# A change to a kernel

A Trainium2 kernel in Tile. Each change is traced through the code before it is run; then its result is given, and at the end why.

## The inputs

From the reference program:

~~~python
D_MODEL = 1024
BATCH = 1
SEQ = 512
DEPTH = 2
DA_HEADS = 4
DA_QK_DIM = 64
DA_V_DIM = 2 * DA_QK_DIM
DA_WIDTH = DA_HEADS * DA_V_DIM
Q_BLOCK = 128
HG_HEADS = 4
HG_K = 128
HG_V = 128
HG_KW = HG_HEADS * HG_K
HG_WIDTH = HG_HEADS * HG_V
HG_CHUNK = 64
SG_GROUPS = 8
SG_CHUNK = 128
SG_WIDTH = D_MODEL
SG_GROUP_DIM = SG_WIDTH // SG_GROUPS
REL_BUCKETS = 32
REL_MAX_DIST = 128
D_FF = -(-8 * D_MODEL // (3 * 256)) * 256
N_EVEN = (DEPTH + 1) // 2
N_ODD = DEPTH // 2
EVEN_SPLITS = (DA_WIDTH, DA_WIDTH, DA_WIDTH, HG_KW, HG_KW, HG_KW, HG_WIDTH, HG_WIDTH)
EVEN_IN = sum(EVEN_SPLITS)
ODD_IN = 2 * SG_WIDTH
EPS = 1e-6
kernel_name = 'hybrid_diffattn_hgrn2_sgu_encoder'
_drawn_inputs = setup_inputs
def setup_inputs(seed: int = 0) -> dict:
    key = jax.random.key(seed)
    ks = jax.random.split(key, 22)
    def nrm(k, shape, scale):
        return jax.random.normal(k, shape, jnp.float32) * scale
    return {
        'x': nrm(ks[0], (BATCH, SEQ, D_MODEL), 1.0),
        'rel_bias': nrm(ks[1], (REL_BUCKETS, DA_HEADS), 0.5),
        'norm_mix': 1.0 + nrm(ks[2], (DEPTH, D_MODEL), 0.02),
        'norm_ffn': 1.0 + nrm(ks[3], (DEPTH, D_MODEL), 0.02),
        'norm_final': 1.0 + nrm(ks[4], (D_MODEL,), 0.02),
        'w_in_even': nrm(ks[5], (N_EVEN, D_MODEL, EVEN_IN), D_MODEL ** -0.5),
        'w_out_even': nrm(ks[6], (N_EVEN, DA_WIDTH + HG_WIDTH, D_MODEL), (DA_WIDTH + HG_WIDTH) ** -0.5),
        'lambda_q1': nrm(ks[7], (N_EVEN, DA_QK_DIM), 0.1),
        'lambda_k1': nrm(ks[8], (N_EVEN, DA_QK_DIM), 0.1),
        'lambda_q2': nrm(ks[9], (N_EVEN, DA_QK_DIM), 0.1),
        'lambda_k2': nrm(ks[10], (N_EVEN, DA_QK_DIM), 0.1),
        'da_subln': 1.0 + nrm(ks[11], (N_EVEN, DA_V_DIM), 0.02),
        'hg_lb_fwd': nrm(ks[12], (N_EVEN, HG_KW), 0.1),
        'hg_lb_bwd': nrm(ks[13], (N_EVEN, HG_KW), 0.1),
        'hg_norm': 1.0 + nrm(ks[14], (N_EVEN, HG_V), 0.02),
        'w_in_odd': nrm(ks[15], (N_ODD, D_MODEL, ODD_IN), D_MODEL ** -0.5),
        'sg_norm': 1.0 + nrm(ks[16], (N_ODD, SG_WIDTH), 0.02),
        'sg_w': nrm(ks[17], (N_ODD, SG_GROUPS, SG_CHUNK, SG_CHUNK), SG_CHUNK ** -0.5),
        'sg_b': 1.0 + nrm(ks[18], (N_ODD, SG_GROUPS, SG_CHUNK), 0.1),
        'w_out_odd': nrm(ks[19], (N_ODD, SG_WIDTH, D_MODEL), SG_WIDTH ** -0.5),
        'w_ffn_in': nrm(ks[20], (DEPTH, D_MODEL, 2 * D_FF), D_MODEL ** -0.5),
        'w_ffn_out': nrm(ks[21], (DEPTH, D_FF, D_MODEL), D_FF ** -0.5),
    }
def setup_inputs(seed=0):
    import zlib
    import numpy as np
    out = dict(_drawn_inputs(seed))
    spreads = {}
    factors = {'norm_ffn': 3.325,
     'norm_final': 23.544,
     'lambda_q2': 6.661,
     'lambda_k2': 8.0,
     'da_subln': 4.415,
     'hg_norm': 6.483,
     'sg_norm': 106.75,
     'lambda_q1': 64.0,
     'lambda_k1': 64.0,
     'sg_b': 21.487}
    for name, (base, spread) in spreads.items():
        noise = np.random.default_rng([zlib.crc32(name.encode()), seed]).standard_normal(out[name].shape)
        drawn = base * np.exp(spread * noise) if base else spread * noise
        out[name] = __import__('jax').numpy.asarray(drawn.astype(out[name].dtype))
    for name, factor in factors.items():
        out[name] = (out[name] * factor).astype(out[name].dtype)
    return out
~~~

## The kernel

This version passes the check below. Lines that stand in the diff are not repeated here, as marked.

~~~python
# ... lines 1 to 3 stand in the diff
from concourse import mybir
from concourse.masks import make_identity
from concourse._compat import with_exitstack
F32 = mybir.dt.float32
F32R = mybir.dt.float32r
U8 = mybir.dt.uint8
AF = mybir.ActivationFunctionType
ALU = mybir.AluOpType
P = 128
S = 512
D = 1024
KC = D // P
NF = 2816 // P
# ... lines 17 to 23 stand in the diff
    tc: tile.TileContext,
    xT: bass.AP,
    we: bass.AP,
    wev: bass.AP,
    woe: bass.AP,
    wo: bass.AP,
    wov: bass.AP,
    woo: bass.AP,
    wfi: bass.AP,
    wfo: bass.AP,
    cols: bass.AP,
    lams: bass.AP,
    rel_bias: bass.AP,
    sgn: bass.AP,
    sgw: bass.AP,
    sgb: bass.AP,
    onehot: bass.AP,
    masks: bass.AP,
    out: bass.AP,
):
# ... lines 44 to 51 stand in the diff
    aux = ctx.enter_context(tc.tile_pool(name="aux", bufs=4, space=bass.MemoryType.PSUM))
# ... lines 53 to 58 stand in the diff
        return sp.tile(list(shape), dt, name=name)
    def pacc(name):
        return acc.tile([P, S], F32, tag="acc", name=name)
    def paux(name):
        return aux.tile([P, S], F32, tag="aux", name=name)
    def f32(ap):
# ... lines 65 to 72 stand in the diff
    plan += [wev[0, i] for i in range(4)]
# ... lines 74 to 92 stand in the diff
        src = plan[i]
        n = src.shape[-1]
        state["next"] += 1
        raw = wp.tile([P, D], F32, tag="raw", name=f"raw{i}")
        nc.sync.dma_start(raw[:, :n], src)
        hi = wp.tile([P, D], F32R, tag="whi", name=f"whi{i}")
        lo = wp.tile([P, D], F32R, tag="wlo", name=f"wlo{i}")
        A.copy(hi[:, :n], raw[:, :n])
        V.tensor_tensor(lo[:, :n], raw[:, :n], f32(hi)[:, :n], ALU.subtract)
        ready.append((hi, lo))
# ... lines 103 to 151 stand in the diff
                dg[:, i].rearrange("p (b c) -> p b c", b=NB),
                ident.rearrange("p (b c) -> p b c", b=1).broadcast_to([P, NB, P]),
# ... lines 154 to 167 stand in the diff
            xp = big(f"x_{self.name}{k}", F32R)
            A.activation(xp[:, 0], h, AF.Copy, scale=g)
            V.scalar_tensor_tensor(out=xp[:, 1], in0=h, scalar=g, in1=f32(xp)[:, 0],
                                   op0=ALU.mult, op1=ALU.subtract)
            self.xs.append(xp)
            self.square(h)
# ... lines 174 to 189 stand in the diff
    make_identity(nc, ident)
    ones = cst.tile([P, 1], F32, name="ones")
    G.memset(ones, 1.0)
    mhalf = cst.tile([P, NB], F32, name="mhalf")
# ... lines 194 to 208 stand in the diff
    G.tensor_copy(maskt, maskf)
    lb = cst.tile([P, 8], F32, name="lb")
    om = cst.tile([P, 8], F32, name="om")
    lraw = colt[:, 42:50]
    le = small("le", (P, 8))
    V.tensor_tensor(le, lraw, lraw, ALU.subtract)
    A.activation(le, le, AF.Exp)
    lr = small("lr", (P, 8))
    V.reciprocal(lr, le)
    V.tensor_tensor(le, le, lr, ALU.mult)
    V.tensor_tensor(lb, le, le, ALU.subtract)
    V.tensor_scalar(om, lb, -1.0, 1.0, ALU.mult, ALU.add)
    lt = tmp("lt", shape=(P, 256))
    nc.sync.dma_start(lt, lams.partition_broadcast(P))
    lprod = tmp("lprod", shape=(P, 128))
    lsum = small("lsum", (P, 2))
    for i in range(2):
        V.tensor_tensor_reduce(lprod[:, i * 64:i * 64 + 64], lt[:, i * 128:i * 128 + 64],
                               lt[:, i * 128 + 64:i * 128 + 128], 1.0, 0.0, ALU.mult, ALU.add,
                               lsum[:, i:i + 1])
    lexp = small("lexp", (P, 2))
    A.activation(lexp, lsum, AF.Exp)
    nlam = cst.tile([P, 1], F32, name="nlam")
    V.tensor_tensor(nlam, lexp[:, 1:2], lexp[:, 0:1], ALU.subtract)
    V.tensor_scalar(nlam, nlam, -0.2, 0.0, ALU.add, ALU.add)
# ... lines 234 to 407 stand in the diff
            mn = small("mn", (P, 2))
# ... lines 409 to 422 stand in the diff
            G.tensor_scalar(es[0], es[0], rs[:, 0:1], 0.0, ALU.mult, ALU.add)
            pr = tmp(f"pr{i}_{h}")
# ... lines 425 to 549 stand in the diff
        d = len(fin)
        n4.square(h)
        c = colt[:, 4 * KC + d:4 * KC + d + 1]
# ... lines 553 to 559 stand in the diff
        nc.sync.dma_start(out[d], fin[d])
def kernel(**inputs):
    import numpy as np
    import concourse.bacc as bacc
    from concourse.bass_utils import run_bass_kernel_spmd
    g = {k: np.asarray(v) for k, v in inputs.items()}
    def tiles(w):
        k, c = w.shape
        return np.ascontiguousarray(
            w.reshape(k // P, P, c // P, P).transpose(2, 1, 0, 3).reshape(c // P, P, k))
    def rows(w):
        return w.reshape(4, 2, P, S).transpose(0, 2, 1, 3).reshape(4, P, 2 * S)
    def col(v):
        return v.reshape(-1, P).T
    wie = g["w_in_even"][0]
    wio = g["w_in_odd"][0]
    cols = np.concatenate(
        [col(g["norm_mix"][0]), col(g["norm_ffn"][0]), col(g["norm_mix"][1]), col(g["norm_ffn"][1]),
         col(g["norm_final"]), col(g["da_subln"][0]), col(g["hg_norm"][0]), col(g["hg_lb_fwd"][0]),
         col(g["hg_lb_bwd"][0])], axis=1)
    lams = np.concatenate([g["lambda_q1"][0], g["lambda_k1"][0], g["lambda_q2"][0], g["lambda_k2"][0]])
    rel = np.arange(D) - (S - 1)
    n = np.abs(rel)
    edges = np.array([12, 16, 23, 32, 46, 64, 91])
# ... lines 584 to 590 stand in the diff
        "we": tiles(wie),
        "wev": np.stack([rows(wie[:, 1024:1536]), rows(wie[:, 3072:3584])]),
        "woe": tiles(g["w_out_even"][0]),
        "wo": tiles(wio[:, :D]),
        "wov": np.stack([rows(wio[:, D:D + S]), rows(wio[:, D + S:])]),
        "woo": tiles(g["w_out_odd"][0]),
        "wfi": np.stack([tiles(w) for w in g["w_ffn_in"]]),
        "wfo": np.stack([tiles(w) for w in g["w_ffn_out"]]),
        "cols": cols,
        "lams": lams,
        "rel_bias": g["rel_bias"],
        "sgn": g["sg_norm"][0],
        "sgw": g["sg_w"][0].transpose(2, 0, 1).reshape(P, D),
        "sgb": g["sg_b"][0].reshape(D),
        "onehot": onehot,
        "masks": masks,
    }
    arrays = {k: np.ascontiguousarray(v) for k, v in arrays.items()}
    nc = bacc.Bacc("TRN2", target_bir_lowering=False, num_devices=1)
    args = [nc.dram_tensor(k, v.shape, mybir.dt.from_np(v.dtype), kind="ExternalInput").ap()
            for k, v in arrays.items()]
    args.append(nc.dram_tensor("outT", (KC, P, S), F32, kind="ExternalOutput").ap())
    with tile.TileContext(nc) as tc:
        encoder_kernel(tc, *args)
    r = run_bass_kernel_spmd(nc, [arrays], core_ids=[0])
    o = r.results[0]["outT"]
    return np.ascontiguousarray(o.reshape(D, S).T).reshape(1, S, D)
~~~

## The check

Each version is built for the chip and then run in the instruction-level simulator with its race detector on. The run must end, and the outputs must be finite and agree with the reference within bounds. A version can fail by a data race, a semaphore race, a deadlock, NaN or inf, wrong values, a read of memory that it has not written, or a refusal by the build. The simulator fills memory that was never written with NaN and refuses most reads of bytes that still belong to an earlier tile. Tile gives a tile its slot at its first write; tiles of one tag take their slots in the order in which the code first writes them, while other ready work may be reordered; a deadlock over slots is found when the kernel is built. The race detector takes semaphore waits and drains, with what follows from them, as order. Queue order serves between TensorE's matmuls and transposes, except in the row-tile case below; on another engine it does not order a compute instruction's write after an earlier compute instruction's read, whatever the distance. It also counts as data races, when nothing orders them, two engines on one PSUM bank and 32-partition quadrant, reads included; two matmuls from different row tiles of one tiling mode into one bank and quadrant; and two Pool instructions in which different Q7 cores both read or both write the same 16 partitions, the cores being counted from each operand's start partition. A wait on an engine's compute instruction covers its earlier compute instructions. Most reads of SBUF or PSUM bytes last written under another tensor's name are refused, padding included.

## Change 1, to the kernel above

~~~diff
--- before.py
+++ after.py
@@ -1,3 +1,4 @@
+from collections import deque
 from contextlib import ExitStack
 import concourse.bass as bass
 import concourse.tile as tile
@@ -17,7 +18,48 @@
 NB = S // P
 EPS = 1e-6
 LOOKAHEAD = 3
-LEVELS = (1, 2, 4, 8, 16, 32, 64, 128, 256)
+N8 = 8
+LEVELS = (1, 2, 4, 8, 16, 32, 64)
+class Flow:
+    def __init__(self):
+        self.t = 0.0
+        self.fill = deque()
+        self.tasks = []
+        self.after = deque()
+    def spend(self, us):
+        self.t += us
+    def task(self, gen, wait=0.0):
+        self.tasks.append([self.t + wait, gen])
+    def when(self, cond, fn):
+        self.after.append((cond, fn))
+        self.settle()
+    def settle(self):
+        while self.after and self.after[0][0]():
+            self.after.popleft()[1]()
+    def advance(self, entry):
+        try:
+            w = next(entry[1])
+            entry[0] = self.t + w
+        except StopIteration:
+            self.tasks.remove(entry)
+        self.settle()
+    def run(self):
+        blocked = None
+        while self.fill or self.tasks:
+            due = [e for e in self.tasks if e[0] <= self.t]
+            if due:
+                self.advance(due[0])
+                continue
+            if self.fill and (blocked is None or blocked()):
+                try:
+                    blocked = next(self.fill[0])
+                except StopIteration:
+                    self.fill.popleft()
+                    blocked = None
+                continue
+            assert self.tasks
+            self.t = min(e[0] for e in self.tasks)
+        assert not self.after
 @with_exitstack
 def encoder_kernel(
     ctx: ExitStack,
@@ -44,8 +86,9 @@
     nc = tc.nc
     cst = ctx.enter_context(tc.tile_pool(name="cst", bufs=1))
     wp = ctx.enter_context(tc.tile_pool(name="wp", bufs=3))
-    bp = ctx.enter_context(tc.tile_pool(name="bp", bufs=34))
-    tp = ctx.enter_context(tc.tile_pool(name="tp", bufs=12))
+    bp = ctx.enter_context(tc.tile_pool(name="bp", bufs=18))
+    hp = ctx.enter_context(tc.tile_pool(name="hp", bufs=N8))
+    tp = ctx.enter_context(tc.tile_pool(name="tp", bufs=11))
     sp = ctx.enter_context(tc.tile_pool(name="sp", bufs=6))
     dp = ctx.enter_context(tc.tile_pool(name="dp", bufs=1, space=bass.MemoryType.DRAM))
     acc = ctx.enter_context(tc.tile_pool(name="acc", bufs=4, space=bass.MemoryType.PSUM))
@@ -53,6 +96,8 @@
     V, A, G, T = nc.vector, nc.scalar, nc.gpsimd, nc.tensor
     def big(name, dt=F32, shape=(P, 2, S)):
         return bp.tile(list(shape), dt, tag="big", name=name)
+    def huge(name, dt):
+        return hp.tile([P, 4, S], dt, tag="huge", name=name)
     def tmp(name, dt=F32, shape=(P, S)):
         return tp.tile(list(shape), dt, tag="tmp", name=name)
     def small(name, shape, dt=F32):
@@ -65,8 +110,17 @@
         return ap.bitcast(F32)
     def blk(ap, b):
         return ap[:, b * P:(b + 1) * P]
-    plan = []
-    plan += [we[m] for m in (12, 16, 20, 13, 17, 21)]
+    flow = Flow()
+    def mm(ps, lhsT, rhs, start, stop):
+        n = 1
+        for d in rhs.shape[1:]:
+            n *= d
+        if rhs.dtype == F32R:
+            flow.spend(0.216 * n / S)
+        else:
+            flow.spend(max(0.1, 0.218 * n / P))
+        T.matmul(ps, lhsT=lhsT, rhs=rhs, start=start, stop=stop)
+    plan = [we[m] for m in (12, 16, 20, 13, 17, 21)]
     plan += [wev[1, i] for i in range(4)]
     plan += [we[m] for m in (14, 18, 22, 15, 19, 23)]
     plan += [we[m] for m in (0, 4, 1, 5)]
@@ -74,19 +128,20 @@
     plan += [we[m] for m in (2, 6, 3, 7)]
     plan += [we[m] for m in (28, 29, 30, 31)]
     plan += [woe[m] for m in range(KC)]
+    pieces = ((0, 8), (8, 16), (16, NF))
     def ffn_plan(l):
         r = []
         for m in range(NF):
             r += [wfi[l, m], wfi[l, NF + m]]
         for d in range(KC):
-            r += [wfo[l, d, :, k0 * P:k1 * P] for k0, k1 in ((0, 8), (8, 16), (16, NF))]
+            r += [wfo[l, d, :, k0 * P:k1 * P] for k0, k1 in pieces]
         return r
     plan += ffn_plan(0)
     plan += [wov[h, i] for h in range(2) for i in range(4)]
     plan += [wo[m] for m in range(KC)]
     plan += [woo[m] for m in range(KC)]
     plan += ffn_plan(1)
-    ready = []
+    ready = deque()
     state = {"next": 0}
     def emit_weight():
         i = state["next"]
@@ -103,49 +158,59 @@
     def weight():
         while len(ready) <= LOOKAHEAD and state["next"] < len(plan):
             emit_weight()
-        return ready.pop(0)
-    def mm3(ps, wt, k, xp, start, stop):
+        return ready.popleft()
+    def steps(ps, wt, k, xp, start, stop):
         hi, lo = wt
-        T.matmul(ps, lhsT=blk(hi, k), rhs=xp[:, 0], start=start, stop=False)
-        T.matmul(ps, lhsT=blk(hi, k), rhs=xp[:, 1], start=False, stop=False)
-        T.matmul(ps, lhsT=blk(lo, k), rhs=xp[:, 0], start=False, stop=stop)
-    def project(xs, name):
+        mm(ps, blk(hi, k), xp[:, 0], start, False)
+        yield
+        mm(ps, blk(hi, k), xp[:, 1], False, False)
+        yield
+        mm(ps, blk(lo, k), xp[:, 0], False, stop)
+        yield
+    def always():
+        return True
+    def project(norm, name, done, cond=always):
         wt = weight()
         ps = pacc(name)
         for k in range(KC):
-            mm3(ps, wt, k, xs[k], k == 0, k == KC - 1)
-        return ps
-    def project_natural(xs, name):
+            while len(norm.xs) <= k:
+                yield lambda: len(norm.xs) > k
+            yield from steps(ps, wt, k, norm.xs[k], k == 0, k == KC - 1)
+        flow.when(cond, lambda: done(ps))
+    def project_natural(norm, name, done, cond=always):
         ps = [pacc(f"{name}{t}") for t in range(NB)]
         for i in range(4):
             hi, lo = weight()
             for j in range(2):
                 k = 2 * i + j
+                while len(norm.xs) <= k:
+                    yield lambda: len(norm.xs) > k
                 wh = hi[:, j * S:(j + 1) * S]
                 wl = lo[:, j * S:(j + 1) * S]
                 for t in range(NB):
-                    xh, xl = blk(xs[k][:, 0], t), blk(xs[k][:, 1], t)
-                    T.matmul(ps[t], lhsT=xh, rhs=wh, start=k == 0, stop=False)
-                    T.matmul(ps[t], lhsT=xh, rhs=wl, start=False, stop=False)
-                    T.matmul(ps[t], lhsT=xl, rhs=wh, start=False, stop=k == KC - 1)
-        return ps
+                    xh, xl = blk(norm.xs[k][:, 0], t), blk(norm.xs[k][:, 1], t)
+                    mm(ps[t], xh, wh, k == 0, False)
+                    yield
+                    mm(ps[t], xh, wl, False, False)
+                    yield
+                    mm(ps[t], xl, wh, False, k == KC - 1)
+                    yield
+        flow.when(cond, lambda: done(ps))
     def split(pair, src):
         A.copy(pair[:, 0], src)
         V.tensor_tensor(pair[:, 1], src, f32(pair)[:, 0], ALU.subtract)
-    def rstat(sq, n, name):
+    def rstat(sqs, n, name):
         ps = paux(f"st_{name}")
         for t in range(NB):
-            T.matmul(ps[:, t:t + 1], lhsT=blk(sq, t), rhs=ones, start=True, stop=True)
+            for i, sq in enumerate(sqs):
+                mm(ps[:, t:t + 1], blk(sq, t), ones, i == 0, i == len(sqs) - 1)
         ms = small("ms", (P, NB))
         V.tensor_scalar(ms, ps[:, 0:NB], 1.0 / n, EPS, ALU.mult, ALU.add)
         r = small("rr", (P, NB))
         G.tensor_tensor(r, ms, mhalf, ALU.pow)
-        return r
-    def spread(r, name):
         rp = small("rp", (P, 2, NB), F32R)
         V.tensor_copy(rp[:, 0], r)
         V.tensor_tensor(rp[:, 1], r, f32(rp)[:, 0], ALU.subtract)
-        ps = paux(f"sp_{name}")
         dg = big(f"dg_{name}", F32R)
         for i in range(2):
             V.tensor_tensor(
@@ -154,14 +219,22 @@
                 f32(rp)[:, i].rearrange("p (b c) -> p b c", c=1).broadcast_to([P, NB, P]),
                 ALU.mult,
             )
-            T.matmul(ps, lhsT=onesr, rhs=dg[:, i], start=i == 0, stop=i == 1)
+        return r, dg
+    def spread(dg, name):
+        ps = paux(f"sp_{name}")
+        for i in range(2):
+            mm(ps, onesr, dg[:, i], i == 0, i == 1)
         return ps
+    rp = ctx.enter_context(tc.tile_pool(name="rp", bufs=2))
     class Norm:
         def __init__(self, gain, name):
             self.gain = gain
             self.name = name
             self.xs = []
             self.sq = None
+            self.n = 0
+            self.R = None
+            self.col = None
         def add(self, h):
             k = len(self.xs)
             g = colt[:, self.gain * KC + k:self.gain * KC + k + 1]
@@ -174,16 +247,21 @@
         def square(self, h):
             sq = tmp(f"sq_{self.name}")
             A.square(sq, h)
+            self.n += 1
             if self.sq is None:
                 self.sq = sq
+            elif self.n < KC:
+                G.tensor_tensor(self.sq, self.sq, sq, ALU.add)
             else:
-                G.tensor_tensor(self.sq, self.sq, sq, ALU.add)
-        def finish(self):
-            self.col = rstat(self.sq, D, self.name)
-            ps = spread(self.col, self.name)
+                flow.task(self.finish(sq), 2.5)
+        def finish(self, sq):
+            self.col, dg = rstat([self.sq, sq], D, self.name)
+            yield 4.0
+            ps = spread(dg, self.name)
             self.R = rp.tile([P, S], F32, tag="R", name=f"R_{self.name}")
             A.copy(self.R, ps)
-    rp = ctx.enter_context(tc.tile_pool(name="rp", bufs=2))
+        def ok(self):
+            return self.R is not None
     colt = cst.tile([P, 50], F32, name="colt")
     nc.sync.dma_start(colt, cols)
     ident = cst.tile([P, P], F32, name="ident")
@@ -194,15 +272,14 @@
     G.memset(mhalf, -0.5)
     onesr = cst.tile([P, P], F32R, name="onesr")
     V.tensor_copy(onesr, ones.broadcast_to([P, P]))
-    norm = Norm(0, "m0")
-    xin = []
+    n0 = Norm(0, "m0")
     for j in range(KC // 2):
         xt = big(f"xin{j}")
         nc.sync.dma_start(xt, xT[j])
         if j == 0:
             emit_weight()
         for i in range(2):
-            norm.add(xt[:, i])
+            n0.add(xt[:, i])
     maskt = cst.tile([P, 7, P], U8, name="maskt")
     maskf = big("maskf", shape=(P, 7, P))
     nc.sync.dma_start(maskf, masks)
@@ -234,174 +311,181 @@
     subln = cst.tile([P, 1], F32, name="subln")
     V.tensor_scalar(subln, colt[:, 40:41], 0.8, 0.0, ALU.mult, ALU.add)
     hgn = colt[:, 41:42]
-    oht = big("oht", shape=(P, D))
-    nc.sync.dma_start(oht[0:32], onehot)
-    rbt = small("rbt", (32, 4))
-    nc.sync.dma_start(rbt, rel_bias)
-    ut = big("ut", shape=(P, D))
-    for i in range(2):
-        ps = paux(f"u{i}")
-        T.matmul(ps[0:4], lhsT=rbt, rhs=oht[0:32, i * S:(i + 1) * S], start=True, stop=True)
-        V.tensor_copy(ut[0:4, i * S:(i + 1) * S], ps[0:4])
-    ud = dp.tile([4, D], F32, name="ud")
-    nc.sync.dma_start(ud, ut[0:4])
     um = dp.tile([4, P, D], F32, name="um")
-    nc.sync.dma_start(um, bass.AP(ud.tensor, ud.offset, [[D, 4], [0, P], [1, D]]))
-    norm.finish()
-    xs, R = norm.xs, norm.R
-    def gla_scores(h):
-        raws = []
-        for n in ("q", "zf", "zb"):
-            ps = project(xs, f"{n}{h}")
-            t = tmp(f"{n}r{h}")
-            V.tensor_tensor(t, ps, R, ALU.mult)
-            raws.append(t)
+    def bias_table():
+        oht = big("oht", shape=(P, D))
+        nc.sync.dma_start(oht[0:32], onehot)
+        rbt = small("rbt", (32, 4))
+        nc.sync.dma_start(rbt, rel_bias)
+        ut = big("ut", shape=(P, D))
+        yield 5.0
+        for i in range(2):
+            ps = paux(f"u{i}")
+            mm(ps[0:4], rbt, oht[0:32, i * S:(i + 1) * S], True, True)
+            V.tensor_copy(ut[0:4, i * S:(i + 1) * S], ps[0:4])
+        ud = dp.tile([4, D], F32, name="ud")
+        nc.sync.dma_start(ud, ut[0:4])
+        nc.sync.dma_start(um, bass.AP(ud.tensor, ud.offset, [[D, 4], [0, P], [1, D]]))
+    flow.task(bias_table(), 20.0)
+    done = set()
+    def gla(h, raws):
+        while h >= 2 and ("gla", h - 2) not in done:
+            yield 1.0
         qr, zf, zb = raws
-        W1, W2, T1 = big(f"W1_{h}"), big(f"W2_{h}"), big(f"T1_{h}")
+        W, TT = huge(f"W_{h}", F32), huge(f"T_{h}", F32)
         for i, z in ((0, zf), (1, zb)):
             c = 4 * i + h
-            A.activation(T1[:, i], z, AF.Sigmoid)
-            kk = W2 if i == 0 else W1
-            A.activation(kk[:, 1], z, AF.Sigmoid, scale=-1.0)
-            G.tensor_scalar(T1[:, i], T1[:, i], om[:, c:c + 1], lb[:, c:c + 1], ALU.mult, ALU.add)
-            G.tensor_scalar(kk[:, 1], kk[:, 1], om[:, c:c + 1], 0.0, ALU.mult, ALU.add)
+            kk = W[:, 1] if i == 0 else W[:, 3]
+            A.activation(TT[:, i], z, AF.Sigmoid)
+            A.activation(kk, z, AF.Sigmoid, scale=-1.0)
+            G.tensor_scalar(TT[:, i], TT[:, i], om[:, c:c + 1], lb[:, c:c + 1], ALU.mult, ALU.add)
+            G.tensor_scalar(kk, kk, om[:, c:c + 1], 0.0, ALU.mult, ALU.add)
         q = tmp(f"qs{h}")
         A.activation(q, qr, AF.Sigmoid)
         V.tensor_tensor(q, q, qr, ALU.mult)
-        V.tensor_tensor(W1[:, 0], q, T1[:, 0], ALU.mult)
-        V.tensor_tensor(W2[:, 0], q, T1[:, 1], ALU.mult)
+        V.tensor_tensor(W[:, 2], q, TT[:, 0], ALU.mult)
+        V.tensor_tensor(W[:, 0], q, TT[:, 1], ALU.mult)
         kfb = tmp(f"kfb{h}")
-        G.tensor_tensor(kfb, W2[:, 1], W1[:, 1], ALU.add)
+        G.tensor_tensor(kfb, W[:, 1], W[:, 3], ALU.add)
+        yield 8.0
         ps = paux(f"id{h}")
         for b in range(NB):
-            T.matmul(blk(ps, b), lhsT=blk(kfb, b), rhs=blk(q, b), start=True, stop=True)
+            mm(blk(ps, b), blk(kfb, b), blk(q, b), True, True)
         att = tmp(f"att{h}")
         A.copy(att, ps)
-        TT = big(f"TT_{h}", shape=(P, D))
-        cur, base, n = T1, 0, S
-        off = 0
-        keep = {}
-        for li, s in enumerate(LEVELS):
-            KQ = big(f"KQ{s}_{h}")
-            def half(w, i, s=s):
-                return w.rearrange("p a (n two s) -> p a n two s", two=2, s=s)[:, :, :, i, :]
-            A.copy(half(KQ, 0), half(W2, 0))
-            A.copy(half(KQ, 1), half(W1, 1))
-            if s <= 64:
+        part = list(W.ap[0])
+        w0 = W.offset
+        t0, n = TT.offset, S
+        nxt = 2 * S
+        def mixed(i, c, n, s):
+            off = w0 + i * S + c
+            return bass.AP(W.tensor, off, [part, [2 * s, n // (2 * s)], [s + 2 * S, 2], [1, s]])
+        def half(i, e, s):
+            return W[:, i:i + 2].rearrange("p a (n two s) -> p a n two s", two=2, s=s)[:, :, :, e, :]
+        for li, s in enumerate(LEVELS + (128,)):
+            if s < P:
+                km = tmp(f"km{s}_{h}")
+                A.copy(km.rearrange("p (n two s) -> p n two s", two=2, s=s), mixed(1, 0, S, s))
+                if s == 1:
+                    yield 1.0
                 ps = paux(f"lv{s}_{h}")
                 for b in range(NB):
-                    T.matmul(blk(ps, b), lhsT=blk(KQ[:, 1], b), rhs=blk(KQ[:, 0], b),
-                             start=True, stop=True)
+                    mm(blk(ps, b), blk(km, b), mixed(0, b * P, P, s), True, True)
                 V.copy_predicated(
                     att.rearrange("p (b c) -> p b c", b=NB),
                     maskt[:, li:li + 1].broadcast_to([P, NB, P]),
                     ps.rearrange("p (b c) -> p b c", b=NB),
                 )
             else:
-                keep[s] = KQ
-            if s == 256:
-                break
-            c0 = cur[:, 0] if cur is T1 else cur[:, base:base + n]
-            step = S if cur is T1 else n
-            part = list(c0.ap[0])
-            te = bass.AP(c0.tensor, c0.offset, [part, [step, 2], [2, n // 2], [0, s]])
-            to = bass.AP(c0.tensor, c0.offset + 1 + step, [part, [-step, 2], [2, n // 2], [0, s]])
-            V.tensor_tensor(half(W1, 1), half(W1, 1), te, ALU.mult)
-            V.tensor_tensor(half(W2, 0), half(W2, 0), to, ALU.mult)
-            if s < 128:
-                nt = TT[:, off:off + n].rearrange("p (a m) -> p a m", a=2)
-                t0 = bass.AP(c0.tensor, c0.offset, [part, [step, 2], [2, n // 2]])
-                t1 = bass.AP(c0.tensor, c0.offset + 1, [part, [step, 2], [2, n // 2]])
-                G.tensor_tensor(nt, t0, t1, ALU.mult)
-                cur, base, n, off = TT, off, n // 2, off + n
-        pairs = []
-        for b in range(NB):
-            ps = paux(f"off{b}_{h}")
-            p1 = b ^ 1
-            oh = 1 - b // 2
-            T.matmul(blk(ps, p1), lhsT=blk(keep[128][:, 1], b), rhs=blk(keep[128][:, 0], p1),
-                     start=True, stop=True)
-            T.matmul(ps[:, oh * 256:oh * 256 + 256], lhsT=blk(keep[256][:, 1], b),
-                     rhs=keep[256][:, 0, oh * 256:oh * 256 + 256], start=True, stop=True)
-            ap = big(f"ap{b}_{h}", F32R)
-            pieces = [(att, b * P, b * P + P)]
-            if b > 0:
-                pieces.append((ps, 0, b * P))
-            if b < NB - 1:
-                pieces.append((ps, b * P + P, S))
-            for src, c0, c1 in pieces:
-                A.copy(ap[:, 0, c0:c1], src[:, c0:c1])
-                V.tensor_tensor(ap[:, 1, c0:c1], src[:, c0:c1], f32(ap)[:, 0, c0:c1], ALU.subtract)
-            pairs.append(ap)
-        return pairs
-    def values(name):
-        ps = project_natural(xs, name)
-        vs = []
-        for t in range(NB):
-            vr = tmp(f"{name}r{t}")
-            A.activation(vr, ps[t], AF.Copy, scale=norm.col[:, t:t + 1])
-            vp = big(f"{name}p{t}", F32R)
-            split(vp, vr)
-            vs.append(vp)
-        return vs
-    def weigh(vs, pairs, h, name):
+                p1 = paux(f"pa_{h}")
+                for b in range(NB):
+                    mm(blk(p1, b), blk(W[:, 3 if b % 2 else 1], b),
+                       blk(W[:, 0 if b % 2 else 2], b ^ 1), True, True)
+                hi = huge(f"ah_{h}", F32R)
+                lo = huge(f"al_{h}", F32R)
+                def diag(x):
+                    return bass.AP(x.tensor, x.offset, [part, [5 * P, NB], [1, P]])
+                def near(x):
+                    return bass.AP(x.tensor, x.offset + P, [part, [10 * P, 2], [3 * P, 2], [1, P]])
+                def put(view, src):
+                    A.copy(view(hi), src)
+                    V.tensor_tensor(view(lo), src, view(f32(hi)), ALU.subtract)
+                put(near, p1.rearrange("p (a b c) -> p a b c", a=2, b=2))
+                put(diag, att.rearrange("p (b c) -> p b c", b=NB))
+            te = bass.AP(TT.tensor, t0, [part, [n, 2], [2, n // 2], [0, s]])
+            to = bass.AP(TT.tensor, t0 + 1 + n, [part, [-n, 2], [2, n // 2], [0, s]])
+            V.tensor_tensor(half(2, 1, s), half(2, 1, s), te, ALU.mult)
+            V.tensor_tensor(half(0, 0, s), half(0, 0, s), to, ALU.mult)
+            if s < P:
+                m = n // 2
+                nt = bass.AP(TT.tensor, TT.offset + nxt, [part, [m, 2], [1, m]])
+                a0 = bass.AP(TT.tensor, t0, [part, [n, 2], [2, m]])
+                a1 = bass.AP(TT.tensor, t0 + 1, [part, [n, 2], [2, m]])
+                G.tensor_tensor(nt, a0, a1, ALU.mult)
+                t0, n, nxt = TT.offset + nxt, m, nxt + 2 * m
+            yield 3.0
+        for e in range(2):
+            p2 = paux(f"pf{e}_{h}")
+            for j in range(2):
+                b = 2 * e + j
+                oh = (1 - e) * 256
+                mm(p2[:, j * 256:j * 256 + 256], blk(W[:, 3 if e else 1], b),
+                   W[:, 0 if e else 2, oh:oh + 256], True, True)
+            def far(x, e=e, oh=oh):
+                return x[:, 2 * e:2 * e + 2, oh:oh + 256]
+            put(far, p2.rearrange("p (a c) -> p a c", a=2))
+        yield 4.0
+        while "vi" not in done:
+            yield 1.0
+        yield from weigh(vals["vi"], hi, lo, h, "b", gla_out)
+        done.add(("gla", h))
+    vals = {}
+    def values(name, norm):
+        def fin(ps):
+            hi, lo = huge(f"{name}h", F32R), huge(f"{name}l", F32R)
+            for t in range(NB):
+                c = norm.col[:, t:t + 1]
+                A.activation(hi[:, t], ps[t], AF.Copy, scale=c)
+                V.scalar_tensor_tensor(out=lo[:, t], in0=ps[t], scalar=c, in1=f32(hi)[:, t],
+                                       op0=ALU.mult, op1=ALU.subtract)
+            vals[name] = (hi, lo)
+            done.add(name)
+        return fin
+    def weigh(vs, hi, lo, h, name, fin):
+        vh, vl = vs
         ps = paux(f"o_{name}{h}")
         for b in range(NB):
-            vh, vl = blk(vs[b][:, 0], h), blk(vs[b][:, 1], h)
-            T.matmul(ps, lhsT=vh, rhs=pairs[b][:, 0], start=b == 0, stop=False)
-            T.matmul(ps, lhsT=vh, rhs=pairs[b][:, 1], start=False, stop=False)
-            T.matmul(ps, lhsT=vl, rhs=pairs[b][:, 0], start=False, stop=b == NB - 1)
+            mm(ps, blk(vh[:, b], h), hi[:, b], b == 0, False)
+            mm(ps, blk(vh[:, b], h), lo[:, b], False, False)
+            mm(ps, blk(vl[:, b], h), hi[:, b], False, b == NB - 1)
         o = tmp(f"or_{name}{h}")
-        A.copy(o, ps)
         sq = tmp(f"os_{name}{h}")
         A.square(sq, ps)
-        r = rstat(sq, P, f"{name}{h}")
-        return o, spread(r, f"{name}{h}")
-    onorm = []
-    opair = []
-    def gla_out(vs, pairs, h):
-        o, ps = weigh(vs, pairs, h, "b")
-        if h % 2 == 0:
-            opair.append(big(f"on{h}"))
-        on = opair[-1][:, h % 2]
+        A.copy(o, ps)
+        yield 2.0
+        _, dg = rstat([sq], P, f"{name}{h}")
+        yield 4.0
+        ps = spread(dg, f"{name}{h}")
+        fin(h, o, ps)
+    ons = {}
+    def gla_out(h, o, ps):
+        if h - h % 2 not in ons:
+            ons[h - h % 2] = big(f"on{h}")
+        on = ons[h - h % 2][:, h % 2]
         V.scalar_tensor_tensor(out=on, in0=o, scalar=hgn, in1=ps, op0=ALU.mult, op1=ALU.mult)
-        onorm.append(on)
-    pend = gla_scores(0)
-    p1 = gla_scores(1)
-    vi = values("vi")
-    gla_out(vi, pend, 0)
-    pend = p1
-    p2 = gla_scores(2)
-    gla_out(vi, pend, 1)
-    p3 = gla_scores(3)
-    gla_out(vi, p2, 2)
-    gla_out(vi, p3, 3)
-    def da_probs(h):
+    mix = {}
+    oas = {}
+    def da_out(h, o, ps):
+        V.scalar_tensor_tensor(out=o, in0=o, scalar=subln, in1=ps, op0=ALU.mult, op1=ALU.mult)
+        if h - h % 2 not in oas:
+            oas[h - h % 2] = huge(f"oa{h}", F32R)
+        pr = oas[h - h % 2][:, 2 * (h % 2):2 * (h % 2) + 2]
+        split(pr, o)
+        mix[h] = pr
+    def da(h, q, k):
+        while h >= 2 and ("da", h - 2) not in done:
+            yield 1.0
         bt = big(f"bt{h}", shape=(P, 896))
         rows = um[h]
         nc.sync.dma_start(bt, bass.AP(rows.tensor, rows.offset + P - 1, [[D - 1, P], [1, 896]]))
-        ps = project(xs, f"dq{h}")
-        q = tmp(f"dq_{h}")
-        V.scalar_tensor_tensor(out=q, in0=ps, scalar=0.125, in1=R, op0=ALU.mult, op1=ALU.mult)
-        Q = big(f"Q_{h}", F32R)
+        QK = huge(f"QK_{h}", F32R)
+        Q, Kh = QK[:, 0:2], QK[:, 2:4]
+        Qf, Kf = f32(QK)[:, 0:2], f32(QK)[:, 2:4]
+        Kl = big(f"Kl_{h}", F32R)
         lo, hi = slice(0, 64), slice(64, 128)
         A.copy(Q[lo, 0], q[lo])
         A.copy(Q[hi, 1], q[hi])
-        V.tensor_tensor(Q[hi, 0], q[lo], f32(Q)[lo, 0], ALU.subtract)
-        V.tensor_tensor(Q[lo, 1], q[hi], f32(Q)[hi, 1], ALU.subtract)
-        ps = project(xs, f"dk{h}")
-        k = tmp(f"dk_{h}")
-        V.tensor_tensor(k, ps, R, ALU.mult)
-        Kh = big(f"Kh_{h}", F32R)
-        Kl = big(f"Kl_{h}", F32R)
+        V.tensor_tensor(Q[hi, 0], q[lo], Qf[lo, 0], ALU.subtract)
+        V.tensor_tensor(Q[lo, 1], q[hi], Qf[hi, 1], ALU.subtract)
         G.memset(f32(Kl)[hi, 0], 0.0)
         G.memset(f32(Kl)[lo, 1], 0.0)
         A.copy(Kh[lo, 0], k[lo])
         A.copy(Kh[hi, 0], k[lo])
         A.copy(Kh[hi, 1], k[hi])
         A.copy(Kh[lo, 1], k[hi])
-        V.tensor_tensor(Kl[lo, 0], k[lo], f32(Kh)[lo, 0], ALU.subtract)
-        V.tensor_tensor(Kl[hi, 1], k[hi], f32(Kh)[hi, 1], ALU.subtract)
+        V.tensor_tensor(Kl[lo, 0], k[lo], Kf[lo, 0], ALU.subtract)
+        V.tensor_tensor(Kl[hi, 1], k[hi], Kf[hi, 1], ALU.subtract)
+        yield 6.0
         probs = []
         for i in range(NB):
             es = []
@@ -409,14 +493,15 @@
             sm = small("sm", (P, 2))
             for m in range(2):
                 ps = paux(f"s{m}_{i}_{h}")
-                T.matmul(ps, lhsT=blk(Q[:, m], i), rhs=Kh[:, m], start=True, stop=False)
-                T.matmul(ps, lhsT=blk(Q[:, m], i), rhs=Kl[:, m], start=False, stop=True)
+                mm(ps, blk(Q[:, m], i), Kh[:, m], True, False)
+                mm(ps, blk(Q[:, m], i), Kl[:, m], False, True)
                 e = tmp(f"e{m}_{i}_{h}")
                 b0 = 384 - i * P
                 V.tensor_tensor_reduce(e, ps, bt[:, b0:b0 + S], -1.0, 0.0, ALU.add, ALU.min,
                                        mn[:, m:m + 1])
                 A.activation(e, e, AF.Exp, bias=mn[:, m:m + 1], scale=-1.0, accum_out=sm[:, m:m + 1])
                 es.append(e)
+                yield 1.0
             rs = small("rs", (P, 2))
             V.reciprocal(rs, sm)
             V.tensor_tensor(rs[:, 1:2], rs[:, 1:2], nlam, ALU.mult)
@@ -425,125 +510,203 @@
             V.scalar_tensor_tensor(out=pr, in0=es[1], scalar=rs[:, 1:2], in1=es[0],
                                    op0=ALU.mult, op1=ALU.add)
             probs.append(pr)
-        pairs = []
+        yield 4.0
+        ph, pl = huge(f"ph_{h}", F32R), huge(f"pl_{h}", F32R)
         for c in range(NB):
             ps = paux(f"pt{c}_{h}")
             for i in range(NB):
+                flow.spend(0.213)
                 T.transpose(out=blk(ps, i), in_=blk(probs[i], c), identity=ident)
-            pt = big(f"pt{c}_{h}", F32R)
-            split(pt, ps)
-            pairs.append(pt)
-        return pairs
-    oa = []
-    def da_out(vs, pairs, h):
-        o, ps = weigh(vs, pairs, h, "a")
-        V.scalar_tensor_tensor(out=o, in0=o, scalar=subln, in1=ps, op0=ALU.mult, op1=ALU.mult)
-        pr = big(f"oa{h}", F32R)
-        split(pr, o)
-        oa.append(pr)
-    p0 = da_probs(0)
-    p1 = da_probs(1)
-    vd = values("vd")
-    da_out(vd, p0, 0)
-    da_out(vd, p1, 1)
-    p2 = da_probs(2)
-    da_out(vd, p2, 2)
-    p3 = da_probs(3)
-    da_out(vd, p3, 3)
-    ob = []
+            A.copy(ph[:, c], ps)
+            V.tensor_tensor(pl[:, c], ps, f32(ph)[:, c], ALU.subtract)
+            yield 0.5
+        yield 2.0
+        while "vd" not in done:
+            yield 1.0
+        yield from weigh(vals["vd"], ph, pl, h, "a", da_out)
+        done.add(("da", h))
+    raw = {}
+    def take(h, n, factor=1.0):
+        def fin(ps):
+            t = tmp(f"{n}r{h}")
+            if factor == 1.0:
+                V.tensor_tensor(t, ps, n0.R, ALU.mult)
+            else:
+                V.scalar_tensor_tensor(out=t, in0=ps, scalar=factor, in1=n0.R,
+                                       op0=ALU.mult, op1=ALU.mult)
+            raw[n, h] = t
+            if n == "zb":
+                flow.task(gla(h, [raw[x, h] for x in ("q", "zf", "zb")]))
+            if n == "dk":
+                flow.task(da(h, raw["dq", h], raw["dk", h]))
+        return fin
+    def gate(h):
+        def fin(ps):
+            g = tmp(f"gr{h}")
+            V.tensor_tensor(g, ps, n0.R, ALU.mult)
+            A.activation(g, g, AF.Silu)
+            G.tensor_tensor(g, g, ons[h - h % 2][:, h % 2], ALU.mult)
+            pr = big(f"ob{h}", F32R)
+            split(pr, g)
+            mix[NB + h] = pr
+        return fin
+    def gla_in(h):
+        for n in ("q", "zf", "zb"):
+            flow.fill.append(project(n0, f"{n}{h}", take(h, n), n0.ok))
+    def da_in(h):
+        flow.fill.append(project(n0, f"dq{h}", take(h, "dq", 0.125), n0.ok))
+        flow.fill.append(project(n0, f"dk{h}", take(h, "dk"), n0.ok))
+    gla_in(0)
+    gla_in(1)
+    flow.fill.append(project_natural(n0, "vi", values("vi", n0), n0.ok))
+    gla_in(2)
+    gla_in(3)
+    da_in(0)
+    da_in(1)
+    flow.fill.append(project_natural(n0, "vd", values("vd", n0), n0.ok))
+    da_in(2)
+    da_in(3)
     for h in range(NB):
-        ps = project(xs, f"g{h}")
-        g = tmp(f"gr{h}")
-        V.tensor_tensor(g, ps, R, ALU.mult)
-        A.activation(g, g, AF.Silu)
-        G.tensor_tensor(g, g, onorm[h], ALU.mult)
-        pr = big(f"ob{h}", F32R)
-        split(pr, g)
-        ob.append(pr)
-    hs = [big(f"h{j}") for j in range(KC // 2)]
-    for j in range(KC // 2):
-        nc.sync.dma_start(hs[j], xT[j])
-    def residual_out(mx, name, nrm, pieces=None):
+        flow.fill.append(project(n0, f"g{h}", gate(h), lambda h=h: ("gla", h) in done))
+    hs = []
+    def load_residual():
+        for j in range(KC // 2):
+            hs.append(big(f"h{j}"))
+            nc.sync.dma_start(hs[j], xT[j])
+        return
+        yield
+    flow.fill.append(load_residual())
+    def residual(d, ps, nrm):
+        hd = hs[d // 2][:, d % 2]
+        V.tensor_tensor(hd, hd, ps, ALU.add)
+        nrm(hd)
+    def out_group(mx, ds, name, nrm):
+        tiles = []
+        for d in ds:
+            tiles.append([d, pacc(f"{name}{d}"), weight(), list(range(KC))])
+        while tiles:
+            for t in tiles:
+                av = [k for k in t[3] if k in mx]
+                if av:
+                    break
+            else:
+                yield lambda: any(k in mx for t in tiles for k in t[3])
+                continue
+            k = av[0]
+            yield from steps(t[1], t[2], k, mx[k], len(t[3]) == KC, len(t[3]) == 1)
+            t[3].remove(k)
+            if not t[3]:
+                tiles.remove(t)
+                residual(t[0], t[1], nrm)
+    def out_proj(mx, name, nrm, first):
+        flow.fill.append(out_group(mx, range(first), name, nrm))
+        for d in range(first, KC):
+            flow.fill.append(out_group(mx, [d], name, nrm))
+    def down(d, gs, name, nrm):
+        ps = pacc(f"{name}{d}")
+        for k0, k1 in pieces:
+            wt = weight()
+            for k in range(k0, k1):
+                while k not in gs:
+                    yield lambda: k in gs
+                yield from steps(ps, (wt[0][:, 0:], wt[1]), k - k0, gs[k], k == 0, k == NF - 1)
+        residual(d, ps, nrm)
+    def ffn(norm, nrm, name):
+        gs, ts, store = {}, {}, {}
+        def gated(m):
+            def fin(ps):
+                t = tmp(f"t{m}{name}")
+                V.tensor_tensor(t, ps, norm.R, ALU.mult)
+                A.activation(t, t, AF.Silu)
+                G.tensor_tensor(t, t, norm.R, ALU.mult)
+                ts[m] = t
+            return fin
+        def upped(m):
+            def fin(ps):
+                t = ts.pop(m)
+                V.tensor_tensor(t, t, ps, ALU.mult)
+                if m < 2 * N8:
+                    if m % 2 == 0:
+                        store[m] = huge(f"g{m}{name}", F32R)
+                    gp = store[m - m % 2][:, 2 * (m % 2):2 * (m % 2) + 2]
+                else:
+                    gp = big(f"g{m}{name}", F32R)
+                split(gp, t)
+                gs[m] = gp
+            return fin
+        for m in range(NF):
+            flow.fill.append(project(norm, f"fg{m}{name}", gated(m), norm.ok))
+            flow.fill.append(project(norm, f"fu{m}{name}", upped(m), norm.ok))
         for d in range(KC):
-            ps = pacc(f"{name}{d}")
-            if pieces is None:
-                wt = weight()
-                for k in range(KC):
-                    mm3(ps, wt, k, mx[k], k == 0, k == KC - 1)
-            else:
-                for k0, k1 in pieces:
-                    wt = weight()
-                    for k in range(k0, k1):
-                        mm3(ps, wt, k - k0, mx[k], k == 0, k == NF - 1)
-            hd = hs[d // 2][:, d % 2]
-            V.tensor_tensor(hd, hd, ps, ALU.add)
-            nrm(hd)
-    def ffn(norm, nrm, name):
-        xs, R = norm.xs, norm.R
-        gs = []
-        for m in range(NF):
-            ps = project(xs, f"fg{m}{name}")
-            t = tmp(f"t{m}{name}")
-            V.tensor_tensor(t, ps, R, ALU.mult)
-            A.activation(t, t, AF.Silu)
-            G.tensor_tensor(t, t, R, ALU.mult)
-            ps = project(xs, f"fu{m}{name}")
-            V.tensor_tensor(t, t, ps, ALU.mult)
-            gp = big(f"g{m}{name}", F32R)
-            split(gp, t)
-            gs.append(gp)
-        residual_out(gs, f"fo{name}", nrm, pieces=((0, 8), (8, 16), (16, NF)))
+            flow.fill.append(down(d, gs, f"fo{name}", nrm))
     n1 = Norm(1, "f0")
-    residual_out(oa + ob, "oe", n1.add)
-    n1.finish()
+    out_proj(mix, "oe", n1.add, 3)
     n2 = Norm(2, "m1")
     ffn(n1, n2.add, "a")
-    n2.finish()
-    xs, R = n2.xs, n2.R
-    sgnt = big("sgnt", shape=(P, D))
-    nc.sync.dma_start(sgnt, sgn.partition_broadcast(P))
-    sgbt = big("sgbt", shape=(P, D))
-    nc.sync.dma_start(sgbt, sgb.partition_broadcast(P))
-    sgwt = big("sgwt", shape=(P, D))
-    nc.sync.dma_start(sgwt, sgw)
-    vg = [big(f"vg{t}", shape=(P, D)) for t in range(NB)]
-    ss = small("ss", (P, 2, NB))
+    odd = {}
+    def odd_load():
+        for n, src in (("sgn", sgn.partition_broadcast(P)), ("sgb", sgb.partition_broadcast(P)), ("sgw", sgw)):
+            odd[n] = big(f"{n}t", shape=(P, D))
+            nc.sync.dma_start(odd[n], src)
+        odd["vg"] = [big(f"vg{t}", shape=(P, D)) for t in range(NB)]
+        odd["ss"] = small("ss", (P, 2, NB))
+        return
+        yield
+    mx = {}
+    def odd_v(hf):
+        def fin(ps):
+            vg, ss = odd["vg"], odd["ss"]
+            for t in range(NB):
+                vv = vg[t][:, hf * S:(hf + 1) * S]
+                A.activation(vv, ps[t], AF.Gelu, scale=n2.col[:, t:t + 1])
+                scr = tmp(f"scr{hf}{t}")
+                V.tensor_tensor_reduce(scr, vv, vv, 1.0, 0.0, ALU.mult, ALU.add, ss[:, hf, t:t + 1])
+            if hf == 1:
+                sm = small("ssum", (P, NB))
+                V.tensor_tensor(sm, ss[:, 0], ss[:, 1], ALU.add)
+                V.tensor_scalar(sm, sm, 1.0 / D, EPS, ALU.mult, ALU.add)
+                r2 = small("r2", (P, NB))
+                G.tensor_tensor(r2, sm, mhalf, ALU.pow)
+                for half in range(2):
+                    for t in range(NB):
+                        vv = vg[t][:, half * S:(half + 1) * S]
+                        V.scalar_tensor_tensor(out=vv, in0=vv, scalar=r2[:, t:t + 1],
+                                               in1=odd["sgn"][:, half * S:(half + 1) * S],
+                                               op0=ALU.mult, op1=ALU.mult)
+                flow.task(mixer(), 12.0)
+        return fin
+    us = {}
+    def odd_u(g):
+        def fin(ps):
+            u = tmp(f"uo{g}")
+            V.tensor_tensor(u, ps, n2.R, ALU.mult)
+            A.activation(u, u, AF.Gelu)
+            us[g] = u
+        return fin
+    def mixer():
+        for g in range(KC):
+            pm = paux(f"mix{g}")
+            for t in range(NB):
+                mm(blk(pm, t), blk(odd["vg"][t], g), blk(odd["sgw"], g), True, True)
+            y = tmp(f"y{g}")
+            V.tensor_tensor(y.rearrange("p (b c) -> p b c", b=NB),
+                            pm.rearrange("p (b c) -> p b c", b=NB),
+                            blk(odd["sgb"], g).rearrange("p (b c) -> p b c", b=1).broadcast_to([P, NB, P]),
+                            ALU.add)
+            while g not in us:
+                yield 0.5
+            V.tensor_tensor(y, y, us.pop(g), ALU.mult)
+            pr = big(f"mx{g}", F32R)
+            split(pr, y)
+            mx[g] = pr
+            yield 1.0
+    flow.fill.append(odd_load())
     for hf in range(2):
-        ps = project_natural(xs, f"vo{hf}")
-        for t in range(NB):
-            vv = vg[t][:, hf * S:(hf + 1) * S]
-            A.activation(vv, ps[t], AF.Gelu, scale=n2.col[:, t:t + 1])
-            scr = tmp(f"scr{hf}{t}")
-            V.tensor_tensor_reduce(scr, vv, vv, 1.0, 0.0, ALU.mult, ALU.add, ss[:, hf, t:t + 1])
-    sm = small("ssum", (P, NB))
-    V.tensor_tensor(sm, ss[:, 0], ss[:, 1], ALU.add)
-    V.tensor_scalar(sm, sm, 1.0 / D, EPS, ALU.mult, ALU.add)
-    r2 = small("r2", (P, NB))
-    G.tensor_tensor(r2, sm, mhalf, ALU.pow)
-    for t in range(NB):
-        for hf in range(2):
-            vv = vg[t][:, hf * S:(hf + 1) * S]
-            V.scalar_tensor_tensor(out=vv, in0=vv, scalar=r2[:, t:t + 1],
-                                   in1=sgnt[:, hf * S:(hf + 1) * S], op0=ALU.mult, op1=ALU.mult)
-    mx = []
+        flow.fill.append(project_natural(n2, f"vo{hf}", odd_v(hf), n2.ok))
     for g in range(KC):
-        ps = project(xs, f"uo{g}")
-        u = tmp(f"uo{g}")
-        V.tensor_tensor(u, ps, R, ALU.mult)
-        A.activation(u, u, AF.Gelu)
-        pm = paux(f"mix{g}")
-        for t in range(NB):
-            T.matmul(blk(pm, t), lhsT=blk(vg[t], g), rhs=blk(sgwt, g), start=True, stop=True)
-        y = tmp(f"y{g}")
-        V.tensor_tensor(y.rearrange("p (b c) -> p b c", b=NB), pm.rearrange("p (b c) -> p b c", b=NB),
-                        blk(sgbt, g).rearrange("p (b c) -> p b c", b=1).broadcast_to([P, NB, P]), ALU.add)
-        G.tensor_tensor(y, y, u, ALU.mult)
-        pr = big(f"mx{g}", F32R)
-        split(pr, y)
-        mx.append(pr)
+        flow.fill.append(project(n2, f"uo{g}", odd_u(g), n2.ok))
     n3 = Norm(3, "f1")
-    residual_out(mx, "oo", n3.add)
-    n3.finish()
+    out_proj(mx, "oo", n3.add, 2)
     n4 = Norm(4, "fin")
     fin = []
     def last(h):
@@ -553,7 +716,7 @@
         A.activation(h, h, AF.Copy, scale=c)
         fin.append(h)
     ffn(n3, last, "b")
-    n4.finish()
+    flow.run()
     for d in range(KC):
         eng = G if d in (1, 4, 7) else V
         eng.tensor_tensor(fin[d], fin[d], n4.R, ALU.mult)
@@ -584,7 +747,7 @@
     bucket = np.where(rel > 0, 16, 0) + np.where(n < 8, n, 8 + (n[:, None] >= edges[None]).sum(1))
     onehot = (np.arange(32)[:, None] == bucket[None, :]).astype(np.float32)
     t = np.arange(P)
-    masks = np.stack([((t[:, None] // s) ^ (t[None, :] // s)) == 1 for s in LEVELS[:7]], axis=1)
+    masks = np.stack([((t[:, None] // s) ^ (t[None, :] // s)) == 1 for s in LEVELS], axis=1)
     masks = masks.astype(np.float32)
     arrays = {
         "xT": g["x"][0].T.reshape(4, 2, P, S).transpose(0, 2, 1, 3),
~~~

### Trace

1. Hunks in order.
- Head: imports `deque`, sets `N8 = 8`, cuts `LEVELS` to 7 entries, adds `Flow`, which only chooses the order in which instructions are written.
- Pools: `big` 34 to 18 slots, new `huge` 8 slots of [P,4,S], `tmp` 12 to 11; `acc` stays 4, `aux` 4.
- `mm`, `plan`, `pieces`, `ready` as deque; `steps`, `project` and `project_natural` become generators with a deferred `done(ps)`.
- `rstat` sums a list of squares in PSUM and also builds `dg`; `Norm.finish` becomes a task started at the eighth square.
- Bias table becomes a task. `gla` uses `W`, `TT`, `ah`, `al` in `huge`, `km` in `tmp`, hand-built patterns.
- `values`, `weigh`, `da` use `huge` for values, QK, transposed probabilities and outputs.
- Output projection, FFN and odd layer: gates 0 to 15 in `huge`, 16 to 21 in `big`; the odd layer keeps `sgn`, `sgb`, `sgw`, `vg0..3` in `big`.
- Tail: `flow.run()` replaces `n4.finish()`; the masks use all of `LEVELS`.

2. Space. Old `big`: 34 x 4096 = 139264 bytes. New: 18 x 4096 + 8 x 8192 = 73728 + 65536 = 139264. `tmp` falls by 2048. The total does not grow, so SBUF space closes.

3. Does `Flow` stop in its own Python? `n0` reaches eight squares before `run`, giving a task at 2.5, then 4.0 more. `q0` spends 24 x 0.216 = 5.2, so `n0.R` exists during the second projection, and at most a few `acc` tiles wait. `advance` calls `settle` after every resume, also after StopIteration, so the line that adds `("gla", h)` to `done` is followed by a test of the deferred gates. `"vi"` and `"vd"` are set by `fin`, called through `when`. The polls end. Nothing printed reaches the `assert` wrongly.

4. Do the scan patterns leave `TT`? It has 2048 columns. Level 1 reads 0 and 512 with n = 512 and writes 512 columns from 1024 (m = 256). The middle level s = 8 has n = 64, m = 32. The last, s = 64, has m = 4 and writes 8. The sum 512+256+128+64+32+16+8 = 1016 ends at 2040. In bounds.
`mixed(1, 0, S, s)` takes plane 1 at even halves and plane 3 at odd halves (`s + 2 * S`), the two k planes; `mixed(0, ...)` takes planes 0 and 2, the q planes. All four are written before level 1.
The diagonal step 5*P gives (b,b). `near` starts at P, with steps 10P and 3P: 128, 512, 1408, 1792, that is (0,1), (1,0), (2,3), (3,2). `far` fills the opposite 256 columns of two rows. Every part of `hi` and `lo` is written before `weigh`.

5. `huge` slots. With gla 0 and 1 open: W, TT, ah, al each, so 8, and `vi` needs 2 more. W_0 and T_0 are released once the far products are read, and those do not depend on `vi`. What remains is ah, al twice plus vi = 6. Later, vd 2 + oa0 + ph, pl twice = 7, and oa2 makes 8. In the FFN, m = 0,2,...,14 gives 8 tiles. No cycle is found here.

6. `big` slots in the first FFN. Live: hs 4, x_f0 8, g16..g21 6, so 18 exactly. During `down`, x_m1 takes the slots of x_f0, whose last projection is over: 4 + 6 + 8 = 18. The g tiles go free after the last `down`, and `dg_m1` follows. It fits.

7. `big` slots in the odd layer. `odd_load` writes `sgn`, `sgb`, `sgw` by DMA, and `odd_v(0)` first writes vg0..vg3 through `A.activation(vv, ps[t], AF.Gelu, ...)`.
Who still holds slots?
- hs0..3: 4, next read in `residual` for `oo`.
- x_m1 0..7: 8, each read by vo0, vo1 and every uo projection.
- sgn, sgb, sgw: 3.
- vg0..vg3: 4.
The sum is 19 against `bufs=18`. Each is a full [P,2,S] or [P,D] tile of 4096 bytes in the same tag. With `dg_m1` already released, vg0, vg1, vg2 take slots 16, 17, 18, and vg3 finds none.

8. Can reordering free one before vg3? Each holder in turn.
- x_m1: its release needs vo1 and uo. vo1 needs four `acc` tiles; vo0 holds four of the four. Slots of vo00..vo02 come back through the vg0..vg2 activations, but vo03 is freed only by the activation that writes vg3. So vo13 has no bank. The uo tiles come later in the `acc` order and cannot pass it.
- sgn: read only after `r2`, which needs `ss[:, 1]`, written from vo1.
- sgb, sgw: read in `mixer`, which multiplies vg including `odd["vg"][3]`.
- hs: updated after `mx`, which comes from `mixer`.
- vg0..vg2: live until `mixer`, through the same chain.
Every release passes through vg3's own first write. The cycle is closed whatever ready work is moved.

9. Is the 8 for x right? `add` makes `xp = big(f"x_{self.name}{k}", F32R)` per k and appends it, and `add` runs for all eight d through `nrm(hd)`. Is hs four? `load_residual` appends KC//2 = 4, updated in place and never reloaded. Could `sgn` be first written after vg? No: `odd_load` stands in `fill` ahead of both vo projections, so its three tiles come first in the tag.

10. Remaining places. In the `oo` stage hs 4 + mx 8 + x_f1 8 = 20, but the `oo` matmuls need only `acc`, whose banks are freed by the residual add, not by x_f1; mx can therefore drain. `tmp` with two open `da` tasks is tight (four `pr` plus two `e` each = 12 against 11), which can only add another slot wait of the same kind. Operands: V and A read PSUM, and the G instructions read only SBUF tiles, `gated` included. The V ops take one PSUM tensor input. `Q[hi, 0]` from `q[lo]` and `Qf[lo, 0]` keeps both inputs on one start partition.

11. Weighing. The sum in step 7 does not depend on `Flow` timing, since `odd_load` stands in `fill` ahead of both vo projections, so its three tiles are held beside the hs, x_m1 and vg tiles when vg3 is to be written. It is met when slots are allotted at build time, before any value is computed. No refusal by an operand rule was found ahead of it. The forecast is a slot deadlock at vg3.

Verdict before the run: it deadlocks (chance of passing: 4 in 100).

### Result

The version deadlocked.

~~~text
DeadlockException: Deadlock detected!
Tile vg3_5224 (needed by I-5383, InstActivation from kernel.py::661) is waiting for a slot of tag 'big' of pool 'bp' (bufs=18); all of that tag's slots are held by h0_2609, h1_2611, h2_2613, h3_2615, sgbt_5217, sgnt_5215, sgwt_5219, vg0_5221, vg1_5222, vg2_5223, x_m10_4567, x_m11_4658, x_m12_4750, x_m13_4842, x_m14_4934, x_m15_5026, x_m16_5118, x_m17_5210.
Tile whi115_5392 (needed by I-5394, InstTensorCopy from kernel.py::155) is waiting for a slot of tag 'whi' of pool 'wp' (bufs=3); all of that tag's slots are held by whi112_5281, whi113_5316, whi114_5346.
Tile vo13_5389 (needed by I-5405, InstMatmult from kernel.py::122) is waiting for a slot of tag 'acc' of pool 'acc' (bufs=4); all of that tag's slots are held by vo03_5229, vo10_5386, vo11_5387, vo12_5388.
Tile raw118_5480 (needed by I-5481, InstDMACopy from kernel.py::152) is waiting for a slot of tag 'raw' of pool 'wp' (bufs=3); all of that tag's slots are held by raw115_5390, raw116_5420, raw117_5450.
If the tiles on a line above must be live at the same time, raise bufs= for their tag or give some of them another tag.
  line 776, in kernel: with tile.TileContext(nc) as tc:
~~~

## Trying a fix

Step 7 found this fault, and step 8 closed its circle. The message holds all 18 `big` slots by h0 to h3, three sg tiles, vg0 to vg2 and x_m10 to x_m17; vg3 is the nineteenth. The `acc` line shows vo03 held and vo13 waiting; `whi` and `raw` queue behind it.

~~~diff
--- before.py
+++ after.py
@@ -649,5 +649,6 @@
             odd[n] = big(f"{n}t", shape=(P, D))
             nc.sync.dma_start(odd[n], src)
-        odd["vg"] = [big(f"vg{t}", shape=(P, D)) for t in range(NB)]
+        vgs = [hp.tile([P, 2, D], F32, tag="huge", name=f"vg{t}") for t in range(2)]
+        odd["vg"] = [vgs[t // 2][:, t % 2] for t in range(NB)]
         odd["ss"] = small("ss", (P, 2, NB))
         return
~~~

The four vg planes become two 8192-byte `huge` tiles, whose slots free after the first FFN's last `down`. `big` then holds 4 + 8 + 3 = 15 when `vg` is written; mx3 can wait for x_m1, and the last x_f1 tiles for mx, without a circle. SBUF space is unchanged. The second FFN's eighth `huge` gate tile waits only for mixer reads. The main risk is a fault hidden behind the build stop, in values or in a race of the unrun code. Chance of passing: 77 in 100.

The patched version passed the check.

The run confirms that moving vg out of `big` cures the deadlock, and that no race or wrong value hid behind it; the patched version was not run on a chip. No wait that the code lacks is added. Two of eight `huge` slots serve vg during the odd layer, so the second FFN's seventh and eighth gate tiles, not the eighth alone, share the wait for mixer reads. In `big`, `mx3` can take the slot of `sgn`; the first tile that needs a slot of x_m1 is `mx4`. No other place has to be mended.

## Why change 1 failed

The rule comes from the check's message: a tile waits for a slot of its tag, and the build stops when every holder's release lies behind the waiting tile's own first write. The odd layer's tiles stood in the same tag before the change, with `bufs=34` against the nineteen that are live once vg3 is written; the `mx` tiles that come after fitted in the rest. That spare room protected them; the cut to 18 removed it.

On a chip. The build stops while the instructions are being ordered, so no program exists and nothing reaches a chip.

The trace in hindsight. The forecast was right. Step 7 decided it by its count, and step 8 by showing that each release passes through vg3. Step 10 left a doubt about `tmp`, "12 against 11": the patched version keeps 11 slots and the same `da` code, so that doubt does not end in a deadlock. Steps 5 and 6 are likewise settled for `huge` and `big` before the odd layer, since the patch leaves those parts alone. Step 5 left the `QK` tiles, and `gla` 2 and 3 beside `vi`, out of its sums for `huge`; the pass shows that their slot waits resolve too. Step 10 counted the `oo` stage but not the first `mx` writes beside x_m1; in the patched version those have 4 + 8 + 2 = 14 tiles in `big` before them once sgn is released, and the run shows that the later waits resolve.

To carry over. When a change cuts the slots of a shared tag, add up the live tiles phase by phase, and for each tile over the count ask whether any holder's last reader can run before that tile's first write. Include the PSUM slots which that same write would free.
